# A change to a kernel

A Trainium2 kernel in raw Bass. Each change is traced through the code before it is run; then its result is given, and at the end why.

## The inputs

From the reference program:

~~~python
D_MODEL = 1024
BATCH = 1
SEQ = 512
DEPTH = 2
N_MIXERS = 2
N_Q_HEADS = 16
N_KV_HEADS = 2
HEAD_DIM = 64
QKV_DIM = (N_Q_HEADS + 2 * N_KV_HEADS) * HEAD_DIM
WINDOW = 128
ATTN_BLOCK = 128
N_REL_BUCKETS = 32
REL_MAX_DISTANCE = 128
CONV_DIM = D_MODEL
CONV_WIDTH = 3
N_GROUPS = 4
EXPERTS_PER_GROUP = 8
N_EXPERTS = N_GROUPS * EXPERTS_PER_GROUP
TOP_K_IN_GROUP = 2
EXPERT_FF = 512
MOE_BLOCK = 128
RMS_EPS = 1e-5
N_ATTN_LAYERS = (DEPTH + 1) // 2
N_CONV_LAYERS = DEPTH // 2
kernel_name = "hybrid_swa_shortconv_hmoe"
_drawn_inputs = setup_inputs
def setup_inputs(seed: int = 0) -> dict:
    key = jax.random.key(seed)
    ks = jax.random.split(key, 24)
    f32 = jnp.float32
    nrm = lambda k, shape, s: (jax.random.normal(k, shape, f32) * s)
    D = D_MODEL
    return {
        "x": nrm(ks[0], (BATCH, SEQ, D), 1.0),
        "norm_mix": 1.0 + nrm(ks[1], (DEPTH, D), 0.02),
        "norm_ffn": 1.0 + nrm(ks[2], (DEPTH, D), 0.02),
        "final_norm": 1.0 + nrm(ks[3], (D,), 0.02),
        "rel_bias": nrm(ks[4], (N_REL_BUCKETS, N_Q_HEADS), 0.5),
        "attn_w_qkv": nrm(ks[5], (N_ATTN_LAYERS, D, QKV_DIM), D ** -0.5),
        "attn_b_qkv": nrm(ks[6], (N_ATTN_LAYERS, QKV_DIM), 0.02),
        "attn_w_o": nrm(ks[7], (N_ATTN_LAYERS, N_Q_HEADS * HEAD_DIM, D), (N_Q_HEADS * HEAD_DIM) ** -0.5),
        "attn_b_o": nrm(ks[8], (N_ATTN_LAYERS, D), 0.02),
        "attn_sinks": nrm(ks[9], (N_ATTN_LAYERS, N_Q_HEADS), 1.0),
        "conv_w_in": nrm(ks[10], (N_CONV_LAYERS, D, 3 * CONV_DIM), D ** -0.5),
        "conv_w": nrm(ks[11], (N_CONV_LAYERS, CONV_WIDTH, CONV_DIM), CONV_WIDTH ** -0.5),
        "conv_w_out": nrm(ks[12], (N_CONV_LAYERS, CONV_DIM, D), CONV_DIM ** -0.5),
        "moe_w_group": nrm(ks[13], (DEPTH, D, N_GROUPS), D ** -0.5),
        "moe_b_group": nrm(ks[14], (DEPTH, N_GROUPS), 0.01),
        "moe_w_expert": nrm(ks[15], (DEPTH, D, N_EXPERTS), D ** -0.5),
        "moe_b_expert": nrm(ks[16], (DEPTH, N_EXPERTS), 0.01),
        "moe_w_gate_up": nrm(ks[17], (DEPTH, N_EXPERTS, D, 2 * EXPERT_FF), D ** -0.5),
        "moe_w_down": nrm(ks[18], (DEPTH, N_EXPERTS, EXPERT_FF, D), EXPERT_FF ** -0.5),
    }
def setup_inputs(seed=0):
    import zlib
    import numpy as np
    out = dict(_drawn_inputs(seed))
    spreads = {}
    factors = {}
    for name, (base, spread) in spreads.items():
        noise = np.random.default_rng([zlib.crc32(name.encode()), seed]).standard_normal(out[name].shape)
        drawn = base * np.exp(spread * noise) if base else spread * noise
        out[name] = __import__('jax').numpy.asarray(drawn.astype(out[name].dtype))
    for name, factor in factors.items():
        out[name] = (out[name] * factor).astype(out[name].dtype)
    return out
~~~

## The kernel

This version passes the check below. Parts that the changes do not touch are left out, as marked.

~~~python
from contextlib import ExitStack
import concourse.bass as bass
from concourse import mybir
P = 128
F32R = mybir.dt.float32r
F32 = mybir.dt.float32
I32 = mybir.dt.int32
U32 = mybir.dt.uint32
ALU = mybir.AluOpType
ACT = mybir.ActivationFunctionType
X = mybir.AxisListType.X
BLOCK = 64
BIG_SLOTS = 2
SMALL_SLOTS = 2
RMS_EPS = 1e-5
MASKED = -1e30
PAD = -3e38
WINDOW = 128
BUCKETS = 32
ARENA = 13328
MAX_DIST = 128
def bucket_bounds():
    import math
    import numpy as np
    exact = BUCKETS // 2
    d = np.arange(WINDOW)
    far = exact + (np.log(np.maximum(d, exact).astype(np.float32) / exact) / math.log(MAX_DIST / exact)
                   * (BUCKETS - exact)).astype(np.int32)
    b = np.where(d < exact, d, np.minimum(far, BUCKETS - 1))
    return [(k, int(d[b == k].min()), int(d[b == k].max())) for k in range(BUCKETS) if (b == k).any()]
def build_trunk(nc, x, norm_mix, norm_ffn, final_norm, rel_bias, w_qkv, b_qkv, w_o, b_o, sinks,
                w_in, conv_w, w_out, w_group, b_group, w_expert, b_expert, w_gate_up, w_down, out):
    _, T, D = x.shape
    TT, DT = T // P, D // P
    L, E = w_gate_up.shape[0], w_gate_up.shape[1]
    FF = w_down.shape[2]
    FT = FF // P
    NG = w_group.shape[2]
    EG = E // NG
    H = sinks.shape[1]
    HD = 64
    KV = (w_qkv.shape[2] - H * HD) // (2 * HD)
    HG = H // KV
    GP = 8
    NR = GP + E
    ROUNDS = T // BLOCK
    HALF = D // 2
    PAIRS = E // 2
    LAST_CUTS = 4
    NONE = 2 * T
    with ExitStack() as ctx:
        def sb(name, shape, dt=F32):
            return ctx.enter_context(nc.sbuf_tensor(name, shape, dt))
        def sem(name):
            return ctx.enter_context(nc.semaphore(name))
# ... lines 56 to 61 left out
        with ExitStack() as first:
            plain = {k: first.enter_context(nc.sbuf_tensor(k, shape, F32)) for k, shape in shared.items()}
        rounded = {k: sb(k + "_parts", shape, F32R) for k, shape in shared.items()}
        big, small, xr, xt, arena = (plain[k] for k in shared)
        h = sb("h", [P, TT, D])
        gain = sb("gain", [P, D])
        ident = sb("ident", [P, P])
        upper = sb("upper", [P, P])
        ones = sb("ones", [P, P])
# ... lines 71 to 84 left out
        ps = [ctx.enter_context(nc.psum_tensor(f"ps{i}", [P, 512], F32)) for i in range(8)]
        toeplitz = nc.dram_tensor("toeplitz", [H, 3 * P], F32, kind="Internal").ap()
        rows_dram = [nc.dram_tensor(f"rows{l}", [2 * NONE, HALF], F32, kind="Internal").ap() for l in range(L)]
        class Carve:
            def __init__(self, at=0):
                self.at = at
            def __call__(self, *shape):
                n = 1
                for s in shape:
                    n *= s
                a = arena[:, self.at:self.at + n]
                self.at += n
                assert self.at <= ARENA, self.at
                if len(shape) == 1:
                    return a
                names = "abcd"[:len(shape)]
                return a.rearrange(f"p ({' '.join(names)}) -> p {' '.join(names)}",
                                   **{k: s for k, s in zip(names[1:], shape[1:])})
# ... lines 103 to 124 left out
        def backwards(a):
            *lead, (step, n) = [list(x) for x in a.ap]
            return bass.AP(tensor=a.tensor, offset=a.offset + (n - 1) * step, ap=[*lead, [-step, n]])
        def parts(a):
            return bass.AP(tensor=rounded[a.tensor.name], offset=a.offset, ap=[list(x) for x in a.ap])
# ... lines 130 to 141 left out
        rt = cut(TT, 256)
        xg = cut(DT, 2 * BLOCK)
        silu = cut(2, FF)
# ... lines 145 to 147 left out
        x_high = cut(TT, D)
        y_rows = cut(2, HALF)
        dcol = cut(TT, 2)
        where_f = cut(2)
        where = cut(2).bitcast(I32)
        picked = rt.rearrange("p t c -> p (t c)")
        hid = gain[:].rearrange("p (j f) -> p j f", j=2)
        early = xt[:].rearrange("p (a k b) c -> p a k (b c)", a=2, k=2)
        stage = [early[:, 0], early[:, 1], late[:, 0], late[:, 1]]
        assert L == 2 and T == 512 and D == 1024 and HG == 8 and KV == 2
        x_in = [sem(f"x_in{t}") for t in range(TT)]
        rows_done = sem("rows_done")
        consts_ready = sem("consts_ready")
# ... lines 161 to 245 left out
        over = [Stage(f"o{l}") for l in range(L)]
        round_ready = [sem(f"round_ready{l}") for l in range(L)]
        over_in = [sem(f"over_in{l}") for l in range(L)]
        QUARTERS = 4
        QC = D // QUARTERS
        BIG_EXPERT = [2, 2 + E + QUARTERS + 1]
        BIG_CONV = 2 + E
        def big_slot(n):
            return n % BIG_SLOTS
        def big_loaded(eng, n, more=0):
            own = sum(big_slot(m) == big_slot(n) for m in range(BIG_CONV - 1, BIG_CONV + QUARTERS + 1) if m < n)
            eng.wait_ge(big_in[big_slot(n)], 16 * (n // BIG_SLOTS + 1 - own) + 16 * more)
        def down_slot(odd, j):
            return (late.rearrange("p a b c -> p (a b) c"), xt[:].rearrange("p (a b) c -> p a (b c)", a=FT))[j] \
                if odd else small[:, j]
        def down_loaded(eng, l, i, odd, j):
            eng.wait_ge(down_in[odd][j], 16 * (i + 1 + l * PAIRS // 2))
        CONV_SPLIT = DT
        KV_W = DT * 2 * KV * HD
        def query_weights(j):
            return big[:, 0, :, j * P:(j + 1) * P], \
                spare[:, KV_W + j % 2 * D:KV_W + (j % 2 + 1) * D].rearrange("p (k n) -> p k n", n=P)
        def queries(n):
            return big[:, 0, n, :].rearrange("p (j c) -> p j c", c=P)
        def key_value_weights():
            return [spare[:, a:a + KV_W].rearrange("p (k n) -> p k n", k=DT) for a in (0, 2 * KV_W)]
        def mix_weights(k):
            return big[:, 1, k, :], spare[:, k * D:(k + 1) * D]
        unit_scores = [scores[:, 0], scores[:, 1], big[:, 0, TT:TT + 2, :].rearrange("p a (b c) -> p (a b) c", c=2 * P)]
        def turned_bank(u, f):
            return ps[(4, 5, 7)[(4 * u + f) % 3]]
        CONV_W = DT * 3 * P
        def conv_weights(j):
            q = j * P // QC
            w = big[:, big_slot(BIG_CONV + q)].rearrange("p a b -> p (a b)")[:, 0:DT * 3 * QC].rearrange(
                "p (a n) -> p a n", n=QC)[:, :, j * P - q * QC:(j + 1) * P - q * QC]
            return w, spare[:, j % 2 * CONV_W:(j % 2 + 1) * CONV_W].rearrange("p (a n) -> p a n", n=P)
        def out_weights(k):
            at = 2 * CONV_W + k * D if k < 2 else (k - 2) * D
            return big[:, big_slot(BIG_CONV + QUARTERS), k, :], spare[:, at:at + D]
        def out_weights_wait(eng, k):
            if k >= 2:
                eng.wait_ge(gates_ps, DT - 1 if k < 5 else DT)
        block = ctx.enter_context(nc.Block())
        @block.sync
        def _(sp):
            def load_big(n, src, dst):
                sp.dma_start(dst, src).then_inc(big_in[big_slot(n)], 16)
            def load_experts_over(l):
                sp.wait_ge(route_ready, l + 1)
                most = sp.value_load(fullest[0:1, 0:1], min_val=0, max_val=T)
                with sp.If(most > BLOCK):
                    with sp.Fori(1, ROUNDS) as r:
                        with sp.If(most > r * BLOCK):
                            with sp.Fori(0, PAIRS) as i:
                                sp.wait_ge(over[l].selected, r * PAIRS + i + (1 - PAIRS))
                                for j in range(2):
                                    e = bass.ds(i * 2 + j, 1)
                                    sp.dma_start(big[:, j], w_gate_up[l, e, :, :].rearrange(
                                        "a (p k) n -> p (a k) n", p=P)).then_inc(over_in[l], 16)
                                    sp.dma_start(small[:, j], w_down[l, e, :, :].rearrange(
                                        "a (p k) n -> p (a k) n", p=P)).then_inc(over_in[l], 16)
                            sp.wait_ge(over[l].down_done, r * E)
                            sp.sem_inc(sp_mark, 1)
                        with sp.Else():
# ... lines 311 to 316 left out
            def load_up(l, es, free):
                for j in range(2):
                    n = BIG_EXPERT[l] + j
                    sp.wait_ge(*free[j])
                    load_big(n, w_gate_up[l, es[j], :, :].rearrange("a (p k) n -> p (a k) n", p=P),
                             big[:, big_slot(n)])
            def load_down(l, es, odd, free):
                for j in range(2):
                    sp.wait_ge(*free[j])
                    sp.dma_start(down_slot(odd, j), w_down[l, es[j], :, :].rearrange("a (p k) n -> p (a k) n", p=P))\
                        .then_inc(down_in[odd][j], 16)
            def load_experts(l, big_free, small_free):
                def experts_of(i):
                    return [bass.ds(i * 2 + j, 1) for j in range(2)]
                def after_up(i):
                    return [(main[l].gu_done, i * 2 - 1 + j) for j in range(2)]
                def after_down(i):
                    return [(main[l].down_done, i * 2 - 3 + j) for j in range(2)]
# ... lines 335 to 350 left out
            def load_rows(l):
                sp.wait_ge(rows_done, l + 1)
                for t in range(TT):
                    sp.dma_start(stage[t], rows_dram[l].rearrange("(k t p c) d -> t p k (c d)", k=2, p=P, c=2)[t])\
                        .then_inc(rows_in[t], 16)
# ... lines 356 to 361 left out
            load_big(0, w_qkv[0, :, 0:H * HD].rearrange("(k p) n -> p k n", p=P), big[:, 0])
            sp.dma_start(bo, b_o[0:1, :].to_broadcast([P, D])).then_inc(bo_in, 16)
            sp.wait_ge(toe_ready, 1)
            sp.dma_start(toeplitz, toe[0:H, :]).then_inc(toe_out, 16)
# ... lines 366 to 373 left out
            sp.dma_start(wr[:, :, GP:NR], w_expert[0].rearrange("(p k) n -> p k n", p=P)).then_inc(router_in[0], 16)
            sp.dma_start(br[:, 0:NG], b_group[0:1, :].to_broadcast([P, NG])).then_inc(router_in[0], 16)
            sp.dma_start(br[:, GP:NR], b_expert[0:1, :].to_broadcast([P, E])).then_inc(router_in[0], 16)
            load_experts(0, [(pT_ps, 4 * TT * KV), (mix_ps, 2 * TT)], [(mix_ps, 2 * TT), (mix_ps, 2 * TT)])
            load_experts_over(0)
# ... lines 379 to 403 left out
        def _(pool):
            nc.gpsimd.memset(eps[:], RMS_EPS).then_inc(eps_ready, 1)
            nc.gpsimd.memset(ident[:], 0.0).then_inc(pool_step, 1)
            nc.gpsimd.memset(ones[:], 1.0).then_inc(pool_step, 1)
            nc.gpsimd.iota(iota[:], [[1, BLOCK]], base=0, channel_multiplier=0,
                           allow_small_or_imprecise_dtypes=True).then_inc(consts_ready, 1)
            nc.gpsimd.iota(base[:], [[-P, TT]], base=NONE, channel_multiplier=-1,
                           allow_small_or_imprecise_dtypes=True).then_inc(consts_ready, 1)
            pool.wait_ge(pool_step, 2)
            nc.gpsimd.affine_select(out=ident[:], in_=ident[:], compare_op=ALU.not_equal, fill=1.0,
# ... lines 414 to 437 left out
            def scatter(S, l, j, i):
                pool.wait_ge(S.row_ready[j], i + 1)
                pool.sem_inc(pool_mark, 1)
                nc.gpsimd.indirect_dma_start(
                    out=rows_dram[l], out_offset=bass.IndirectOffsetOnAxis(ap=where[:, j:j + 1], axis=0),
                    in_=y_rows[:, j, :], in_offset=None,
                    bounds_check=2 * NONE - 1, oob_is_err=False).then_inc(S.scattered[j], 16)
            for l in range(L):
                S = main[l]
# ... lines 447 to 456 left out
                with pool.If(most > BLOCK):
                    with pool.Fori(1, ROUNDS) as r:
                        with pool.If(most > r * BLOCK):
                            with pool.Fori(0, PAIRS) as i:
                                for j in range(2):
                                    scatter(over[l], l, j, r * PAIRS + i - PAIRS)
                                for j in range(2):
                                    pool.wait_ge(over[l].scattered[j], (r * PAIRS + i + (1 - PAIRS)) * 16)
                        with pool.Else():
                            pool.nop()
# ... lines 467 to 474 left out
        def _(act):
            def load_gain(i):
                src = [norm_mix[0:1, :], norm_ffn[0:1, :], norm_mix[1:2, :], norm_ffn[1:2, :],
                       final_norm.rearrange("(a d) -> a d", a=1)][i]
                act.dma_start(gain[:], src.to_broadcast([P, D])).then_inc(gain_in, 16)
            def load_router(l):
                act.dma_start(wr[:, :, 0:NG], w_group[l].rearrange("(p k) n -> p k n", p=P)).then_inc(router_in[l], 16)
                act.dma_start(wr[:, :, GP:NR], w_expert[l].rearrange("(p k) n -> p k n", p=P)).then_inc(router_in[l], 16)
                act.dma_start(br[:, 0:NG], b_group[l:l + 1, :].to_broadcast([P, NG])).then_inc(router_in[l], 16)
                act.dma_start(br[:, GP:NR], b_expert[l:l + 1, :].to_broadcast([P, E])).then_inc(router_in[l], 16)
            def root(i, t):
                if i == 0:
                    act.wait_ge(x_in[t], 16)
                elif i % 2 == 1:
                    act.wait_ge(mix_used, TT * (i - 1) + 2 * t + 2)
                else:
                    act.wait_ge(h_ready, TT * (i // 2 - 1) + t + 1)
                nc.scalar.activation(x_high[:, t] if i % 2 else squares_at, h[:, t, :], ACT.Square,
                                     accum_out=ss[:, t:t + 1]).then_inc(squares, 1)
                act.wait_ge(squares, TT * i + t + 1)
                if i > 0:
                    act.wait_ge(xr_ready, TT * (i - 1) + t + 1)
                nc.scalar.activation(rstd[:, t:t + 1], ss[:, t:t + 1], ACT.Sqrt,
                                     bias=eps[:], scale=1.0 / D).then_inc(root_ready, 1)
            def take_turned(i, t):
                if i in (0, 2):
                    if i == 2 and t == 0:
                        act.wait_ge(h_ready, 2)
                    for half in range(2):
                        act.wait_ge(xt_ps, 8 * i + 2 * t + half + 1)
                        nc.scalar.activation(parts(xt[:, 4 * half:4 * half + 4, t * P:(t + 1) * P]),
                                             ps[(2 * t + half) % 4][:].rearrange("p (a b) -> p a b", b=P), ACT.Copy)\
                            .then_inc(xt_high, 1)
                    return
                act.wait_ge(xt_ps, 8 * i + 2 * t + 1)
                nc.scalar.activation(xt[:, 0:4, t * P:(t + 1) * P],
                                     ps[2 * t % 4][:].rearrange("p (a b) -> p a b", b=P), ACT.Copy).then_inc(xt_even, 1)
                nc.scalar.activation(parts(x_high[:, t]), xr[:, t, :], ACT.Copy).then_inc(x_high_ready, 1)
            def norm(i):
                for t in range(TT):
                    root(i, t)
                    if t >= 1 and i < 4:
                        take_turned(i, t - 1)
                if i < 4:
                    take_turned(i, TT - 1)
                    act.wait_ge(xr_ready, TT * (i + 1))
                if i in (0, 2):
                    load_gain(i + 1)
# ... lines 523 to 526 left out
            def split_high(w, high):
                nc.scalar.activation(parts(high), w, ACT.Copy).then_inc(w_high, 1)
            norm(0)
            big_loaded(act, 0)
# ... lines 531 to 535 left out
            nc.scalar.activation(keys[HD:P, 0, :], keys[0:HD, 0, :], ACT.Copy)
            nc.scalar.activation(keys[0:HD, 1, :], keys[HD:P, 1, :], ACT.Copy).then_inc(keys_ready, 1)
            def att_exp(u):
                b = u % 3
                act.wait_ge(peak_ready, u + 1)
                hi = P if u < KV else 2 * P
                nc.scalar.activation(sink_e[:, b, :], sink_e[:, b, :], ACT.Exp).then_inc(sink_ready, 1)
                for k in range(HG):
                    nc.scalar.activation(unit_scores[b][:, k, 0:hi], unit_scores[b][:, k, 0:hi], ACT.Exp,
                                         bias=peak[:, b, k:k + 1], accum_out=sums[:, b, k:k + 1])\
                        .then_inc(probs_ready, 1)
            def att_scale(u):
                b = u % 3
                hi = P if u < KV else 2 * P
                act.wait_ge(rden_ready, 2 * u + 2)
                for k in range(HG // 2, HG):
                    nc.scalar.activation(unit_scores[b][:, k, 0:hi], unit_scores[b][:, k, 0:hi], ACT.Copy,
                                         scale=rden[:, b, k:k + 1]).then_inc(scaled_act, 1)
            def att_turn(u):
                for f in range(4):
                    act.wait_ge(pT_ps, 4 * u + f + 1)
                    nc.scalar.activation(probsT[:, 2 * f:2 * f + 2],
                                         turned_bank(u, f)[:].rearrange("p (a c q) -> p a c q", a=2, c=2),
                                         ACT.Copy).then_inc(pT_ready, 1)
            def att_take_out(u):
                n, g = u // KV, u % KV
                act.wait_ge(o_ps, u + 1)
                nc.scalar.activation(parts(xt[:, 4 * g:4 * g + 4, n * P:(n + 1) * P]),
                                     ps[6][:].rearrange("p (a b) -> p a b", b=P), ACT.Copy).then_inc(oT_high, 1)
            U = TT * KV
            att_exp(0)
# ... lines 567 to 574 left out
            def router(l):
                act.wait_ge(shift_ready, 2 * l + 1)
                nc.scalar.activation(rt[:, :, 16:20], rt[:, :, 16:20], ACT.Exp).then_inc(exp_ready, 1)
                act.wait_ge(shift_ready, 2 * l + 2)
                nc.scalar.activation(rt[:, :, 20:21], rt[:, :, 20:21], ACT.Exp).then_inc(exp_ready, 1)
            def take_picked(S, i):
                act.wait_ge(S.gathered, i * 2 + 1)
                for half in range(2):
                    ins = nc.scalar.activation(picked[:, half * HALF:(half + 1) * HALF], ps[half][:], ACT.Copy)
                ins.then_inc(S.rows_taken, 1)
            def take(S, i):
                act.wait_ge(S.gathered, i * 2 + 2)
                for half in range(2):
                    ins = nc.scalar.activation(xg[:, 4 * half:4 * half + 4, :],
                                               ps[half][:].rearrange("p (a b) -> p a b", a=4), ACT.Copy)
                ins.then_inc(S.rows_taken, 1)
            def swish(S, n, j):
                act.wait_ge(S.gu_done, n + 1)
                nc.scalar.activation(silu[BLOCK:P, j, :], ps[2 + j][0:BLOCK, :], ACT.Silu).then_inc(S.silu_ready, 1)
            def take_hidden(S, n, j):
                act.wait_ge(S.turned, n + 1)
                nc.scalar.activation(hidT[:, j], ps[4 + j][:, 0:FT * BLOCK].rearrange("p (a b) -> p a b", a=FT),
                                     ACT.Copy).then_inc(S.hidT_ready, 1)
            def pair(S, i, last=False):
                for j in range(2):
                    swish(S, i * 2 + j, j)
                take_hidden(S, i * 2, 0)
                if not last:
                    take_picked(S, i + 1)
                take_hidden(S, i * 2 + 1, 1)
                if not last:
                    take(S, i + 1)
            def experts(l):
                S = main[l]
# ... lines 609 to 633 left out
            def split_conv(j):
                if j * P % QC == 0:
                    q = j * P // QC
                    act.wait_ge(conv_in[q % 2], 16 * 3 * (q // 2 + 1))
                if j >= 2:
                    act.wait_ge(gates_ps, j - 1)
                else:
                    act.wait_ge(rows_done, 1)
                split_high(*conv_weights(j))
            def split_out(ks):
                for k in ks:
                    out_weights_wait(act, k)
                    split_high(*out_weights(k))
# ... lines 647 to 652 left out
            for j in range(DT):
                act.wait_ge(gates_ps, j + 1)
                if j >= 2:
                    act.wait_ge(conv_ready, j - 1)
                nc.scalar.activation(c_gate[:, j % 2, :], ps[3 * (j % 2) + 1][:], ACT.Copy).then_inc(c_ready, 1)
                if j + 2 < DT:
                    split_conv(j + 2)
# ... lines 660 to 670 left out
        def _(pe):
            def turn_tile(i, t):
                pe.wait_ge(xr_ready, TT * i + t + 1)
                for half in range(2):
                    f = 2 * t + half
                    if f >= 4:
                        pe.wait_ge(xt_odd if half else xt_even, TT * i + (f - 4) // 2 + 1)
                    for a in range(4):
                        d = half * 4 + a
                        mm = nc.tensor.transpose(ps[f % 4][:, a * P:(a + 1) * P],
                                                 xr[:, t, d * P:(d + 1) * P], ident[:])
                    mm.then_inc(xt_ps, 1)
                if t == TT - 1:
                    pe.wait_ge(xt_even, TT * (i + 1))
                    pe.wait_ge(xt_odd, TT * (i + 1))
            def turn(i):
                for t in range(TT):
                    turn_tile(i, t)
            def split_product(bank, left, left_low, right, right_low, start, stop):
                for a, b in ((left, right), (left, right_low), (left_low, right)):
                    mm = nc.tensor.matmul(bank, parts(a), parts(b), start=start and a is left and b is right,
                                          stop=stop and a is left_low)
                return mm
# ... lines 694 to 720 left out
            U = TT * KV
# ... lines 722 to 771 left out
            for u in range(U):
# ... lines 773 to 775 left out
                att_out(u)
            def logits(l, t):
                if t == 0:
                    pe.wait_ge(router_in[l], 16 * (4 + (3 if l else 0)))
                pe.wait_ge(xt_even, TT * (2 * l + 1) + t + 1)
                pe.wait_ge(xt_odd, TT * (2 * l + 1) + t + 1)
                for d in range(DT):
                    mm = nc.tensor.matmul(ps[4][:, t * NR:(t + 1) * NR], xt[:, d, t * P:(t + 1) * P], wr[:, d, :],
                                          start=(d == 0), stop=(d == DT - 1))
                mm.then_inc(logits_ps, 1)
            def project(first, i, product):
                for t in range(TT):
                    for ks in ([range(5), range(5, DT)] if t == 0 else [range(DT)]):
                        for half in range(2):
                            f = 2 * t + half
                            if f >= 2:
                                pe.wait_ge(mix_used, first + f - 1)
                            for k in ks:
                                mm = product(ps[6 + f % 2][:], t, half, k)
                            if k == DT - 1:
                                mm.then_inc(mix_ps, 1)
                    if t >= 1:
                        turn_tile(i, t - 1)
                    if t >= 2:
                        logits(i // 2, t - 2)
                logits(i // 2, TT - 2)
                turn_tile(i, TT - 1)
                logits(i // 2, TT - 1)
            def attention_product(bank, t, half, k):
                if t == 0 and half == 0:
                    pe.wait_ge(wo_split, k + 1)
                w, high = mix_weights(k)
                cols = slice(half * HALF, (half + 1) * HALF)
                return split_product(bank, xt[:, k, t * P:(t + 1) * P], xt_low[:, k, t], high[:, cols], w[:, cols],
                                     k == 0, k == DT - 1)
            pe.wait_ge(oT_ready, U)
            project(0, 1, attention_product)
            def router(l):
                pe.wait_ge(mask_ready, l + 1)
                ranks = ps[5][:, 0:TT * E].rearrange("p (t e) -> p t e", e=E)
                nc.tensor.matmul(ranks[:, 0:TT], upper[:], rt[:, :, 224:256], start=True, stop=False)
                for t in range(TT - 1):
                    mm = nc.tensor.matmul(ranks[:, t + 1:TT], ones[:],
                                          rt[:, t:t + 1, 224:256].to_broadcast([P, TT - 1 - t, E]),
                                          start=False, stop=(t == TT - 2))
                mm.then_inc(rank_ps, 1)
                for t in range(TT):
                    mm = nc.tensor.matmul(ps[7][:, 0:E], ones[:], rt[:, t, 224:256], start=(t == 0), stop=(t == TT - 1))
                mm.then_inc(rank_ps, 1)
            def pick(S, i):
                pe.wait_ge(S.selected, i + 1)
                for t in range(TT):
                    for x in (x_high, xr):
                        for half in range(2):
                            mm = nc.tensor.matmul(ps[half][:], parts(sel[:, t].rearrange("p j s -> p (j s)")),
                                                  parts(x[:, t, half * HALF:(half + 1) * HALF]),
                                                  start=(t == 0 and x is x_high), stop=(t == TT - 1 and x is xr))
                mm.then_inc(S.gathered, 1)
            def turn_picked(S, i):
                for t in range(TT):
                    nc.tensor.matmul(ps[4][:, 0:2], parts(sel[:, t].rearrange("p j s -> p (j s)")), parts(dcol[:, t, :]),
                                     start=(t == 0), stop=(t == TT - 1))
                pe.wait_ge(S.rows_taken, i * 2 + 1)
                for d in range(DT):
                    mm = nc.tensor.transpose(ps[d // 4][:, (d % 4) * P:(d % 4 + 1) * P],
                                             picked[:, d * P:(d + 1) * P], ident[:])
                mm.then_inc(S.gathered, 1)
            def gate_up(S, j, w, cuts=None):
                for k in range(DT):
                    if cuts and k % (DT // LAST_CUTS) == 0:
                        pe.wait_ge(cuts[k * LAST_CUTS // DT], 16)
                    for half in range(2):
                        mm = nc.tensor.matmul(ps[2 + j][half * BLOCK:(half + 1) * BLOCK, :],
                                              xg[:, k, j * BLOCK:(j + 1) * BLOCK], w[:, k, half * FF:(half + 1) * FF],
                                              start=(k == 0), stop=(k == DT - 1))
                mm.then_inc(S.gu_done, 1)
            def turn_hidden(S, n, j):
                pe.wait_ge(S.hid_ready, n + 1)
                pe.sem_inc(pe_mark, 1)
                for k in range(FT):
                    mm = nc.tensor.transpose(ps[4 + j][:, k * BLOCK:(k + 1) * BLOCK],
                                             hid[BLOCK:P, j, k * P:(k + 1) * P], ident[BLOCK:P, BLOCK:P])
                mm.then_inc(S.turned, 1)
            def down(S, n, j, w):
                pe.wait_ge(S.hidT_ready, n + 1)
                for k in range(FT):
                    for half in range(2):
                        mm = nc.tensor.matmul(ps[6 + j][half * BLOCK:(half + 1) * BLOCK, :], hidT[:, j, k, :],
                                              w[:, k, half * HALF:(half + 1) * HALF],
                                              start=(k == 0), stop=(k == FT - 1))
                mm.then_inc(S.down_done, 1)
            def experts(l):
                S = main[l]
                b0 = BIG_EXPERT[l]
                pe.wait_ge(x_split, TT * (l + 1))
                pick(S, 0)
                turn_picked(S, 0)
                def up(i, j):
                    big_loaded(pe, b0 + j, i)
                    if j == 0:
                        pe.wait_ge(S.rows_taken, i * 2 + 2)
                    gate_up(S, j, big[:, big_slot(b0 + j)])
                def turn(m, odd, j):
                    turn_hidden(S, (m * 2 + odd) * 2 + j, j)
                def finish(m, odd, j):
                    down_loaded(pe, l, m, odd, j)
                    down(S, (m * 2 + odd) * 2 + j, j, down_slot(odd, j))
                def pair(m, odd):
                    i = m * 2 + odd
                    up(i, 0)
                    up(i, 1)
                    pe.wait_ge(S.where_ready, i + 1)
                    turn(m, odd, 0)
                    pick(S, i + 1)
                    finish(m, odd, 0)
                    turn(m, odd, 1)
                    turn_picked(S, i + 1)
                    finish(m, odd, 1)
# ... lines 894 to 905 left out
                with pe.If(most > BLOCK):
                    with pe.Fori(1, ROUNDS) as r:
                        with pe.If(most > r * BLOCK):
                            with pe.Fori(0, PAIRS) as i:
                                q = r * PAIRS + i - PAIRS
                                pick(over[l], q)
                                turn_picked(over[l], q)
                                pe.wait_ge(over[l].rows_taken, q * 2 + 2)
                                pe.wait_ge(over[l].where_ready, q + 1)
                                pe.wait_ge(over_in[l], (r * PAIRS + i + (1 - PAIRS)) * 64)
                                for j in range(2):
                                    gate_up(over[l], j, big[:, j])
                                for j in range(2):
                                    turn_hidden(over[l], q * 2 + j, j)
# ... lines 920 to 939 left out
            def conv_product(bank, t, half, k):
                if t == 0 and half == 0:
                    pe.wait_ge(w_split, CONV_SPLIT + DT + k + 1)
                w, high = out_weights(k)
                cols = slice(half * HALF, (half + 1) * HALF)
                rows = slice(t * P, (t + 1) * P)
                return split_product(bank, gated[:, k, rows], gated_low[:, k, rows], high[:, cols], w[:, cols],
                                     k == 0, k == DT - 1)
# ... lines 948 to 952 left out
        def _(dve):
            steps = [0]
            V = nc.vector
            def step(ins):
                ins.then_inc(dve_step, 1)
                steps[0] += 1
                dve.wait_ge(dve_step, steps[0])
            def norm_tile(i, t):
                dve.wait_ge(root_ready, TT * i + t + 1)
                step(V.reciprocal(rstd[:, t:t + 1], rstd[:, t:t + 1]))
                if t == 0:
                    dve.wait_ge(gain_in, 16 * (i + 1))
                out, hs, gs = xr[:, t, :], h[:, t, :], gain[:]
                if i in (1, 3):
                    out = out.rearrange("q (k p) -> q p k", p=P)
                    hs, gs = (a.rearrange("q (p k) -> q p k", p=P) for a in (hs, gs))
                V.scalar_tensor_tensor(out=out, in0=hs, scalar=rstd[:, t:t + 1],
                                       in1=gs, op0=ALU.mult, op1=ALU.mult).then_inc(xr_ready, 1)
            def take_turned(i, t):
                if i in (0, 2):
                    for half in range(2):
                        dve.wait_ge(xt_high, TT * i + 2 * t + half + 1)
                        ds = slice(4 * half, 4 * half + 4)
                        V.tensor_tensor(parts(xt_low[:, ds, t]), ps[(2 * t + half) % 4][:].rearrange(
                            "p (a b) -> p a b", b=P), parts(xt[:, ds, t * P:(t + 1) * P]), ALU.subtract)\
                            .then_inc(xt_odd if half else xt_even, 1)
                    return
                dve.wait_ge(xt_ps, 8 * i + 2 * t + 2)
                V.tensor_copy(xt[:, 4:8, t * P:(t + 1) * P],
                              ps[(2 * t + 1) % 4][:].rearrange("p (a b) -> p a b", b=P)).then_inc(xt_odd, 1)
            def norm(i, produce, ahead=False):
                if ahead:
                    produce(0)
                for t in range(TT):
                    if not ahead:
                        produce(t)
                    elif t + 1 < TT:
                        produce(t + 1)
                    norm_tile(i, t)
                    if t >= 1 and i < 4:
                        take_turned(i, t - 1)
                if i < 4:
                    take_turned(i, TT - 1)
            step(V.memset(toe[0:H, :], MASKED))
            norm(0, lambda t: dve.wait_ge(x_in[t], 16))
            dve.wait_ge(small_ps, 1)
            for b, lo, hi in bucket_bounds():
                x0, x1 = P - 1 + lo, P + hi
                ins = V.tensor_copy(toe[0:H, x0:x1], ps[6][0:H, b:b + 1].to_broadcast([H, x1 - x0]))
            ins.then_inc(toe_ready, 1)
            V.tensor_copy(bq, ps[6][:, BUCKETS:BUCKETS + DT + 2])
            step(V.tensor_copy(sink.rearrange("q g (p i) -> q g p i", p=2),
                               sink_row.rearrange("q (g i p) -> q g p i", g=KV, p=2)))
            def split_low(n, w, high):
                dve.wait_ge(w_high, n + 1)
                V.tensor_tensor(parts(w), w, parts(high), ALU.subtract).then_inc(w_split, 1)
# ... lines 1009 to 1011 left out
            for g in range(KV):
                half = slice(g * HD, (g + 1) * HD)
                ins = V.tensor_scalar(backwards(keys[half, g, :]), ps[4][half, :], bk[half, :], None, ALU.add)
            ins.then_inc(qk_ready, 1)
            dve.wait_ge(qk_ps, 2)
            V.tensor_scalar(backwards(valuesT), ps[5][:], bv, None, ALU.add).then_inc(qk_ready, 1)
# ... lines 1018 to 1027 left out
            U = TT * KV
            def att_bias(u):
# ... lines 1030 to 1033 left out
                for hh in range(HG):
# ... lines 1035 to 1037 left out
                    ins = V.tensor_tensor_reduce(unit_scores[b][:, k, 0:hi], ps[k // 2][:, (k % 2) * 2 * P:(k % 2) * 2 * P + hi],
                                                 bias[:, g, k, 0:hi], 1.0, PAD, ALU.add, ALU.max, peak[:, b, k:k + 1])
                    ins.then_inc(score_ready, 1)
                dve.wait_ge(score_ready, HG * (u + 1))
                step(V.tensor_tensor(peak[:, b, :], peak[:, b, :], sink[:, g, :], ALU.max))
# ... lines 1043 to 1058 left out
            def att_take_out(u):
                n, g = u // KV, u % KV
                dve.wait_ge(oT_high, u + 1)
                V.tensor_tensor(parts(xt_low[:, 4 * g:4 * g + 4, n]), ps[6][:].rearrange("p (a b) -> p a b", b=P),
                                parts(xt[:, 4 * g:4 * g + 4, n * P:(n + 1) * P]), ALU.subtract).then_inc(oT_ready, 1)
# ... lines 1064 to 1071 left out
            att_take_out(U - 1)
            dve.wait_ge(h_biased, TT)
            def add_mix(l):
                def add(t):
                    for half in range(2):
                        f = 2 * t + half
                        dve.wait_ge(mix_ps, 2 * TT * l + f + 1)
                        hs = h[:, t, half * HALF:(half + 1) * HALF]
                        V.tensor_tensor(hs, ps[6 + f % 2][:], hs, ALU.add).then_inc(mix_used, 1)
                    dve.wait_ge(mix_used, 2 * TT * l + 2 * t + 2)
                return add
            def add_rows(l):
                def add(t):
                    dve.wait_ge(rows_in[t], 16 * (l + 1))
                    step(V.scalar_tensor_tensor(out=h[:, t, :], in0=stage[t][:, 0, :], scalar=gate1[:, t:t + 1],
                                                in1=h[:, t, :], op0=ALU.mult, op1=ALU.add))
                    V.scalar_tensor_tensor(out=h[:, t, :], in0=stage[t][:, 1, :], scalar=gate2[:, t:t + 1],
                                           in1=h[:, t, :], op0=ALU.mult, op1=ALU.add).then_inc(h_ready, 1)
                    dve.wait_ge(h_ready, TT * l + t + 1)
                return add
            def router(l):
# ... lines 1093 to 1098 left out
                i1, i2 = rt[:, :, 29:30], rt[:, :, 30:31]
                prod = rt[:, :, 132:164]
                ig, em = rt[:, :, 104:112], rt[:, :, 112:120]
                idx = rt[:, :, 120:128].bitcast(U32)
                gs, s2 = rt[:, :, 128:129], rt[:, :, 129:130]
                m2 = rt[:, :, 192:224]
                m12 = rt[:, :, 224:256]
                io = iota[:, 0:E].unsqueeze(1).to_broadcast([P, TT, E])
                dve.wait_ge(logits_ps, TT * (l + 1))
                step(V.tensor_tensor(lg, ps[4][:, 0:TT * NR].rearrange("p (t n) -> p t n", t=TT),
                                     br[:].unsqueeze(1).to_broadcast([P, TT, NR]), ALU.add))
                for t in range(TT):
                    ins = V.max(gm[:, t, :], gp[:, t, :])
# ... lines 1112 to 1135 left out
                step(V.tensor_tensor(m12, io, i1.to_broadcast([P, TT, E]), ALU.is_equal))
                V.tensor_tensor(m12, m12, m2, ALU.add).then_inc(mask_ready, 1)
                dve.wait_ge(mask_ready, l + 1)
                V.scalar_tensor_tensor(out=dest[:], in0=m2, scalar=-float(T),
# ... lines 1140 to 1155 left out
            def select(S, pair_at):
                ranks = rank[:, :, pair_at]
                V.tensor_tensor(parts(sel), iota[:].unsqueeze(1).unsqueeze(1).to_broadcast([P, TT, 2, BLOCK]),
                                ranks.unsqueeze(3).to_broadcast([P, TT, 2, BLOCK]), ALU.is_equal)
                V.tensor_copy(parts(dcol), dest[:, :, pair_at]).then_inc(S.selected, 1)
            def hidden(S, n, j):
                dve.wait_ge(S.silu_ready, n + 1)
                V.tensor_tensor(hid[BLOCK:P, j, :].rearrange("q (k p) -> q p k", p=P),
                                silu[BLOCK:P, j, :].rearrange("q (p k) -> q p k", p=P),
                                ps[2 + j][BLOCK:P, :].rearrange("q (p k) -> q p k", p=P), ALU.mult)\
                    .then_inc(S.hid_ready, 1)
            def find_rows(S, i, taken=None):
                dve.wait_ge(S.gathered, i * 2 + 2)
                if taken is not None:
                    dve.wait_ge(S.row_ready[0], taken)
                for j in range(2):
                    for c in range(2):
                        ins = V.tensor_scalar(where_f[c * BLOCK:(c + 1) * BLOCK, j:j + 1],
                                              ps[4][j * BLOCK:(j + 1) * BLOCK, j:j + 1], -2.0, float(2 * NONE + c),
                                              ALU.mult, ALU.add)
                ins.then_inc(S.where_ready, 1)
            def take_rows(S, n, i, j, free=None):
                dve.wait_ge(S.down_done, n + 1)
                if j == 0:
                    dve.wait_ge(S.where_ready, i + 1)
                    if free is not None:
                        for b in range(2):
                            dve.wait_ge(S.scattered[b], free)
                    V.tensor_copy(where, where_f)
                V.tensor_copy(y_rows[:, j, :], ps[6 + j][:]).then_inc(S.row_ready[j], 1)
            def experts(l):
                S = main[l]
                find_rows(S, 0)
                def pair(i, free, last=False):
                    if not last:
                        select(S, bass.ds(i * 2 + 2, 2))
                    hidden(S, i * 2, 0)
                    hidden(S, i * 2 + 1, 1)
                    take_rows(S, i * 2, i, 0, free)
                    if not last:
                        find_rows(S, i + 1, i + 1)
                    take_rows(S, i * 2 + 1, i, 1)
# ... lines 1198 to 1203 left out
                with dve.If(most > BLOCK):
                    for j in range(2):
                        dve.wait_ge(S.scattered[j], 16 * PAIRS)
                    with dve.Fori(1, ROUNDS) as r:
                        with dve.If(most > r * BLOCK):
# ... lines 1209 to 1211 left out
                            with dve.Fori(0, PAIRS) as i:
# ... lines 1213 to 1219 left out
                                for j in range(2):
                                    dve.wait_ge(over[l].scattered[j], (q + 1) * 16)
                        with dve.Else():
                            dve.nop()
# ... lines 1224 to 1258 left out
_INS = ['x', 'norm_mix', 'norm_ffn', 'final_norm', 'rel_bias', 'attn_w_qkv', 'attn_b_qkv', 'attn_w_o',
        'attn_b_o', 'attn_sinks', 'conv_w_in', 'conv_w', 'conv_w_out', 'moe_w_group', 'moe_b_group',
        'moe_w_expert', 'moe_b_expert', 'moe_w_gate_up', 'moe_w_down']
_OUT = ((1, 512, 1024), 'float32')
def kernel(**inputs):
# ... lines 1264 to 1269 left out
    for name in _INS:
        a = _np.ascontiguousarray(inputs[name])
        arrays[f"in_{name}_dram"] = a
        args.append(nc.dram_tensor(f"in_{name}_dram", a.shape, _mybir.dt.from_np(a.dtype), kind="ExternalInput").ap())
    args.append(nc.dram_tensor("out_dram", _OUT[0], _mybir.dt.from_np(_np.dtype(_OUT[1])), kind="ExternalOutput").ap())
# ... lines 1275 to 1278 left out
~~~

## The check

Each version is built for the chip and then run in the instruction-level simulator with its race detector on. The run must end, and the outputs must be finite and agree with the reference within bounds. A version can fail by a data race, a semaphore race, a deadlock, NaN or inf, wrong values, a read of memory that it has not written, or a refusal by the build. The simulator fills memory that was never written with NaN and refuses most reads of bytes that still belong to an earlier tile.

## Change 1, to the kernel above

~~~diff
--- before.py
+++ after.py
@@ -151,6 +151,7 @@
         where_f = cut(2)
         where = cut(2).bitcast(I32)
         picked = rt.rearrange("p t c -> p (t c)")
+        marks = silu.rearrange("p a b -> p (a b)")[:, 0:TT * E].rearrange("p (t e) -> p t e", e=E)
         hid = gain[:].rearrange("p (j f) -> p j f", j=2)
         early = xt[:].rearrange("p (a k b) c -> p a k (b c)", a=2, k=2)
         stage = [early[:, 0], early[:, 1], late[:, 0], late[:, 1]]
@@ -512,8 +513,10 @@
                 nc.scalar.activation(parts(x_high[:, t]), xr[:, t, :], ACT.Copy).then_inc(x_high_ready, 1)
             def norm(i):
                 for t in range(TT):
+                    if t >= 1 and i in (1, 3):
+                        take_turned(i, t - 1)
                     root(i, t)
-                    if t >= 1 and i < 4:
+                    if t >= 1 and i in (0, 2):
                         take_turned(i, t - 1)
                 if i < 4:
                     take_turned(i, TT - 1)
@@ -578,16 +581,16 @@
                 act.wait_ge(shift_ready, 2 * l + 2)
                 nc.scalar.activation(rt[:, :, 20:21], rt[:, :, 20:21], ACT.Exp).then_inc(exp_ready, 1)
             def take_picked(S, i):
-                act.wait_ge(S.gathered, i * 2 + 1)
+                act.wait_ge(S.gathered, i * 3 + 1)
                 for half in range(2):
-                    ins = nc.scalar.activation(picked[:, half * HALF:(half + 1) * HALF], ps[half][:], ACT.Copy)
-                ins.then_inc(S.rows_taken, 1)
+                    nc.scalar.activation(picked[:, half * HALF:(half + 1) * HALF], ps[half][:], ACT.Copy)\
+                        .then_inc(S.rows_taken, 1)
             def take(S, i):
-                act.wait_ge(S.gathered, i * 2 + 2)
                 for half in range(2):
-                    ins = nc.scalar.activation(xg[:, 4 * half:4 * half + 4, :],
-                                               ps[half][:].rearrange("p (a b) -> p a b", a=4), ACT.Copy)
-                ins.then_inc(S.rows_taken, 1)
+                    act.wait_ge(S.gathered, i * 3 + half + 2)
+                    nc.scalar.activation(xg[:, 4 * half:4 * half + 4, :],
+                                         ps[half][:].rearrange("p (a b) -> p a b", a=4), ACT.Copy)\
+                        .then_inc(S.rows_taken, 1)
             def swish(S, n, j):
                 act.wait_ge(S.gu_done, n + 1)
                 nc.scalar.activation(silu[BLOCK:P, j, :], ps[2 + j][0:BLOCK, :], ACT.Silu).then_inc(S.silu_ready, 1)
@@ -783,6 +786,10 @@
                     mm = nc.tensor.matmul(ps[4][:, t * NR:(t + 1) * NR], xt[:, d, t * P:(t + 1) * P], wr[:, d, :],
                                           start=(d == 0), stop=(d == DT - 1))
                 mm.then_inc(logits_ps, 1)
+            def keep_busy(n):
+                for _ in range(n):
+                    nc.tensor.matmul(ps[5][:], ident[:], ident[:].unsqueeze(1).to_broadcast([P, 4, P]),
+                                     start=True, stop=True)
             def project(first, i, product):
                 for t in range(TT):
                     for ks in ([range(5), range(5, DT)] if t == 0 else [range(DT)]):
@@ -794,13 +801,14 @@
                                 mm = product(ps[6 + f % 2][:], t, half, k)
                             if k == DT - 1:
                                 mm.then_inc(mix_ps, 1)
+                            if t >= 1 and half == 0:
+                                turn_tile(i, t - 1)
                     if t >= 1:
-                        turn_tile(i, t - 1)
-                    if t >= 2:
-                        logits(i // 2, t - 2)
-                logits(i // 2, TT - 2)
+                        logits(i // 2, t - 1)
+                keep_busy(3)
                 turn_tile(i, TT - 1)
                 logits(i // 2, TT - 1)
+                keep_busy(5)
             def attention_product(bank, t, half, k):
                 if t == 0 and half == 0:
                     pe.wait_ge(wo_split, k + 1)
@@ -813,12 +821,13 @@
             def router(l):
                 pe.wait_ge(mask_ready, l + 1)
                 ranks = ps[5][:, 0:TT * E].rearrange("p (t e) -> p t e", e=E)
-                nc.tensor.matmul(ranks[:, 0:TT], upper[:], rt[:, :, 224:256], start=True, stop=False)
+                nc.tensor.matmul(ranks[:, 0:TT], upper[:], marks, start=True, stop=False)
                 for t in range(TT - 1):
                     mm = nc.tensor.matmul(ranks[:, t + 1:TT], ones[:],
-                                          rt[:, t:t + 1, 224:256].to_broadcast([P, TT - 1 - t, E]),
+                                          marks[:, t:t + 1, :].to_broadcast([P, TT - 1 - t, E]),
                                           start=False, stop=(t == TT - 2))
                 mm.then_inc(rank_ps, 1)
+            def count(l):
                 for t in range(TT):
                     mm = nc.tensor.matmul(ps[7][:, 0:E], ones[:], rt[:, t, 224:256], start=(t == 0), stop=(t == TT - 1))
                 mm.then_inc(rank_ps, 1)
@@ -835,11 +844,13 @@
                 for t in range(TT):
                     nc.tensor.matmul(ps[4][:, 0:2], parts(sel[:, t].rearrange("p j s -> p (j s)")), parts(dcol[:, t, :]),
                                      start=(t == 0), stop=(t == TT - 1))
-                pe.wait_ge(S.rows_taken, i * 2 + 1)
                 for d in range(DT):
+                    if d % 4 == 0:
+                        pe.wait_ge(S.rows_taken, i * 4 + d // 4 + 1)
                     mm = nc.tensor.transpose(ps[d // 4][:, (d % 4) * P:(d % 4 + 1) * P],
                                              picked[:, d * P:(d + 1) * P], ident[:])
-                mm.then_inc(S.gathered, 1)
+                    if d % 4 == 3:
+                        mm.then_inc(S.gathered, 1)
             def gate_up(S, j, w, cuts=None):
                 for k in range(DT):
                     if cuts and k % (DT // LAST_CUTS) == 0:
@@ -869,11 +880,12 @@
                 b0 = BIG_EXPERT[l]
                 pe.wait_ge(x_split, TT * (l + 1))
                 pick(S, 0)
+                count(l)
                 turn_picked(S, 0)
                 def up(i, j):
                     big_loaded(pe, b0 + j, i)
                     if j == 0:
-                        pe.wait_ge(S.rows_taken, i * 2 + 2)
+                        pe.wait_ge(S.rows_taken, i * 4 + 4)
                     gate_up(S, j, big[:, big_slot(b0 + j)])
                 def turn(m, odd, j):
                     turn_hidden(S, (m * 2 + odd) * 2 + j, j)
@@ -910,7 +922,7 @@
                                 q = r * PAIRS + i - PAIRS
                                 pick(over[l], q)
                                 turn_picked(over[l], q)
-                                pe.wait_ge(over[l].rows_taken, q * 2 + 2)
+                                pe.wait_ge(over[l].rows_taken, q * 4 + 4)
                                 pe.wait_ge(over[l].where_ready, q + 1)
                                 pe.wait_ge(over_in[l], (r * PAIRS + i + (1 - PAIRS)) * 64)
                                 for j in range(2):
@@ -989,7 +1001,7 @@
                     elif t + 1 < TT:
                         produce(t + 1)
                     norm_tile(i, t)
-                    if t >= 1 and i < 4:
+                    if t >= 1 and i in (0, 2):
                         take_turned(i, t - 1)
                 if i < 4:
                     take_turned(i, TT - 1)
@@ -1075,6 +1087,8 @@
                 def add(t):
                     for half in range(2):
                         f = 2 * t + half
+                        if half == 1 and t >= 1:
+                            take_turned(2 * l + 1, t - 1)
                         dve.wait_ge(mix_ps, 2 * TT * l + f + 1)
                         hs = h[:, t, half * HALF:(half + 1) * HALF]
                         V.tensor_tensor(hs, ps[6 + f % 2][:], hs, ALU.add).then_inc(mix_used, 1)
@@ -1102,7 +1116,7 @@
                 idx = rt[:, :, 120:128].bitcast(U32)
                 gs, s2 = rt[:, :, 128:129], rt[:, :, 129:130]
                 m2 = rt[:, :, 192:224]
-                m12 = rt[:, :, 224:256]
+                m12 = marks
                 io = iota[:, 0:E].unsqueeze(1).to_broadcast([P, TT, E])
                 dve.wait_ge(logits_ps, TT * (l + 1))
                 step(V.tensor_tensor(lg, ps[4][:, 0:TT * NR].rearrange("p (t n) -> p t n", t=TT),
@@ -1165,7 +1179,7 @@
                                 ps[2 + j][BLOCK:P, :].rearrange("q (p k) -> q p k", p=P), ALU.mult)\
                     .then_inc(S.hid_ready, 1)
             def find_rows(S, i, taken=None):
-                dve.wait_ge(S.gathered, i * 2 + 2)
+                dve.wait_ge(S.gathered, i * 3 + 3)
                 if taken is not None:
                     dve.wait_ge(S.row_ready[0], taken)
                 for j in range(2):
~~~

### Trace

**Step 1. Hunks in order.**
1. `marks`: a new view of the first TT*E = 128 columns of `silu` (1024 columns).
2. ACT `norm`: for i = 1, 3 `take_turned(i, t-1)` precedes `root(i, t)`.
3. `take_picked`/`take`: `gathered` is counted by 3 and `rows_taken` by 4 per pair. Banks 0 and 1, `picked`, `xg`.
4. `keep_busy(n)`: dummy matmuls into ps[5].
5. `project`: `turn_tile(i, t-1)` sits between the halves, `logits(t-1)` after them, with `keep_busy(3)` and `(5)`.
6. PE `router`: the rank matmuls read `marks`. The ps[7] matmuls become `count(l)`.
7. `turn_picked`: `rows_taken` waits at d = 0 and 4, increments at d = 3 and 7.
8. PE `experts`: `count(l)` after `pick(S, 0)`; `up` waits for `i*4+4`. The overflow loop waits for `q*4+4`.
9. DVE `norm`/`add_mix`: the odd norms' turned tile is taken inside `add`.
10. DVE `router`: `m12 = marks`. `find_rows` waits for `i*3+3`.

**Step 2. Is `marks` legal and written before the rank matmuls?** `silu = cut(2, FF)` has 2*512 columns; 4*32 = 128 fit. DVE writes `m12` by `is_equal` and then the add with `.then_inc(mask_ready, 1)`; PE waits for `mask_ready` l+1. The broadcast operand is [P, TT-1-t, 32], at most 96 columns. These are SBUF operands on VectorE and TensorE, so legal. `swish` later overwrites `silu[BLOCK:P, j, :]`, but only after `gu_done`, which follows the rank matmuls on PE's in-order matmul stream. The rank read is covered.

**Step 3. Can the odd norms deadlock?** Take i = 1, assuming `ahead=False`, the default; the call itself is left out. PE t = 0 makes f = 0, 1. DVE `add(0)` consumes them, and `norm_tile(1,0)` raises `xr_ready` to 5. PE t = 1, half 0: f = 2 waits for `mix_used` 1, then `turn_tile(1,0)` waits for `xr_ready` 5 and gives `xt_ps` 9, 10. DVE `add(1)` consumes f = 2, then `take_turned(1,0)` waits for `xt_ps` 10, then half 1. PE f = 3 waits for `mix_used` 2, already met. `logits(0,0)` needs `xt_even` and `xt_odd` 5; ACT takes tile 0 before `root(1,1)`, so that value comes without waiting for `mix_used` 4.
At t = 2, f = 4 waits for `mix_used` 3 and f = 5 for 4, both from `add(1)`. `turn_tile(1,2)`, inside t = 3, waits for `xt_even`/`xt_odd` 5, given earlier. The tail `turn_tile(1,3)` needs `xr_ready` 8, and DVE ends with `take_turned(1,3)`. On these lines the loop drains.

**Step 4. Does `keep_busy` collide in ps[5]?** It runs after the last `mix_ps` increment, hence after the attention outputs were consumed. The turned-bank reads feed `probsT` for `att_out`, whose waits are left out. The first rank matmul follows on the same engine with `start=True`, so dummy results are not added in. `ident` broadcast to [P, 4, P] streams 512 columns into one bank, which is legal. Nothing printed reads ps[5] in that window.

**Step 5. Do the new counts meet?** Pair 0: `pick` makes `gathered` 1; ACT copies banks 0 and 1, making `rows_taken` 1 and 2. PE waits for 1, transposes d = 0..3 into bank 0, `gathered` 2; waits for 2, d = 4..7 into bank 1, `gathered` 3. ACT takes at 2 and 3, `rows_taken` 3 and 4; `up` waits for 4. Pair 1: 4, then 5, 6, then 8. Pair 15: `gathered` 46, 47, 48 and `rows_taken` 61 to 64. `find_rows` waits for 3, 6, ..., 48, after both transposes and the ps[4] matmuls. In overflow, q = 0 needs 4 on its own semaphore. Each bank is read by ACT before its transposes overwrite it. The counts agree.

**Step 6. What does `count(l)` read?** Its line is unchanged: `nc.tensor.matmul(ps[7][:, 0:E], ones[:], rt[:, t, 224:256], ...)`. The assignment that made columns 224:256 the two-choice mask is now `m12 = marks`. The printed router writes `m2` at 192:224 and the mask in `silu`. No printed line writes `rt[:, :, 224:256]` as mask any more; `count` reads earlier arena contents. Whether attention touched those exact bytes in layer 0 depends on carve lines left out. The summed loads are therefore not the expert loads.

**Step 7. Is that read ordered with anything that writes those columns?** `picked = rt.rearrange("p t c -> p (t c)")` covers all 1024 columns of `rt`. PE now issues `pick(S, 0)`, `count(l)`, `turn_picked(S, 0)`. The last matmul of `pick` carries `mm.then_inc(S.gathered, 1)`. ACT `take_picked(S, 0)` waits only for `gathered` 1 and writes `picked[:, 0:512]` (t = 0, 1) and then `picked[:, 512:1024]` (t = 2, 3).
The `count` reads at flat columns 224:256, 480:512, 736:768 and 992:1024 come after the very matmul that releases ACT. Could another wait close this? `count` increments `rank_ps`, and `take_picked` does not wait for it. PE's first wait for `rows_taken` stands after `count`, and protects only PE from ACT. The Trainium skill's architecture page says engines run in parallel and are ordered only through semaphores, so PE program order does not restrain ACT.
Before the change the counting matmuls stood in `router`, ahead of `pick`, so `gathered` covered them. That order is now removed. The two accesses are unordered.

**Step 8. Could left-out lines alter this?** ACT `experts` and the DVE consumer of ps[7] are partly left out. A DVE wait for the second `rank_ps` before the first `select` would deadlock against `pick`'s wait for `selected`; no printed line establishes one. An ACT wait on the counts before `take_picked` is not printed either.

**Step 9. Weighing.** The hand-off counts and the odd-norm reorder hold on the printed lines. `count` is faulty twice: it reads columns that no longer hold the mask, and it reads them while `take_picked` may overwrite them. The unordered pair is present in layer 0 at the first expert pair whatever the timing. Wrong loads appear later, through `fullest`, and an unwritten read depends on the carve. The forecast is a data race on `rt`/`picked` between PE and ACT.

Verdict before the run: it fails with a data race (chance of passing: 4 in 100).

### Result

The version failed with a data race.

~~~text
RaceCondition: Single-core race (core 0)
WRITE(arena) without proper synchronization with prior op READ(arena) which is PE instruction #767, but this WRITE is only synchronized with PE instructions through #766.
Prior Instruction I-2372 :  PE Matmult out=[dt.float32@ps7_set:[[512, 128], [1, 32]]] in=[dt.float32@arena_set+4320:[[13328, 128], [1, 32]], dt.float32@ones_set:[[128, 128], [1, 128]]] start_tensor_calc=True stop_tensor_calc=False tile_size=(128, 128) tile_position=(0, 0) 
Current Instruction I-1030 : ACT Activation wait:S[gathered_m0]>=1 out=[dt.float32@arena_set+4096:[[13328, 128], [1, 512]]] in=[dt.float32@ps0_set:[[512, 128], [1, 512]], 0, 1, 0] func=ActivationFunctionType.Copy  update:S[rows_taken_m0]++1
~~~

## Trying a fix

Steps 6 and 7 found this. PE #767 reads arena column 4320 = 4096 + 224, the t = 0 slice of `rt` in `count`; the ACT `picked` write over 4096:4608 waits only for `gathered_m0` >= 1, which covers PE through #766. `count` must read the mask in `marks`.

~~~diff
--- before.py
+++ after.py
@@ -830,5 +830,5 @@
             def count(l):
                 for t in range(TT):
-                    mm = nc.tensor.matmul(ps[7][:, 0:E], ones[:], rt[:, t, 224:256], start=(t == 0), stop=(t == TT - 1))
+                    mm = nc.tensor.matmul(ps[7][:, 0:E], ones[:], marks[:, t, :], start=(t == 0), stop=(t == TT - 1))
                 mm.then_inc(rank_ps, 1)
             def pick(S, i):
~~~

`marks` lies in `silu`, outside `picked`, and already holds the mask behind `mask_ready`. Its next printed writer, `swish`, waits for `gu_done`, raised by PE after `count`, so `count` may stay behind `pick`. No count or space total changes. The remaining risk is in the left-out reader of ps[7]: it must finish before `down` reuses that bank, and must not wait for the second `rank_ps` before the first `select`. A pass is likely. Chance of passing: 88 in 100.

The patched version passed the check.

The run confirms that `count` may stay behind `pick` once it reads `marks`, and that the left-out reader of ps[7] harms neither the build nor this run; the patched version was not run on a chip. The patch cures both faults, the race and the lost mask, and gives up no part of the change. No run tested the other hunks alone.

## Why change 1 failed

Engines run in parallel and are ordered only by semaphores; the rule comes from the Trainium skill's architecture page. An increment on a matmul covers that matmul and the ones before it on PE, never a later one. Before the change the counting matmuls stood in `router`, so `gathered` covered them. A chip is harmed too (not run): ACT may overwrite the operand mid-read, and those columns no longer held the mask.

The trace in hindsight. The forecast was right. Step 7 decided it, and the message names exactly its pair, in layer 0.

Step 6's second fault, the operand that is no longer the mask, is real in the printed code. No run reported it alone, and the patched version lacks it. Steps 3, 4, 6 and 8 lean on left-out lines; step 3 also supposes `ahead=False`. The patched version changes only this operand, so its pass settles in the simulator the doubts over a deadlock, `keep_busy`, a conflicting `rank_ps` wait and the hand-off counts of the main pairs. The overflow counts are settled only if some expert's load exceeded `BLOCK`, which nothing printed shows. Whether the `rt` columns that `count` reads for t = 1 to 3 were unwritten in layer 0 stays open.

To carry over. When matmuls are moved past the one whose increment releases another engine, check, under any view name, that their operands do not overlap what that engine then writes, and that their outputs do not share a PSUM bank and quadrant with what it then reads or writes, unless another wait orders the two accesses. When a value is moved to another buffer, check every remaining reader of the old columns.
